# A change to a kernel

A Trainium2 kernel in raw Bass. Each change is traced through the code before it is run; then its result is given, and at the end why.

## The inputs

From the reference program:

~~~python
D_MODEL = 1024
BATCH = 1
SEQ = 256
DEPTH = 2
GRID_W = 64
CTX_LEN = 256
N_MOD = 9
SC_WIDTH = 512
SC_KSIZE = 3
ML_HEADS = 4
ML_DQK = 128
ML_DV = 256
ML_CHUNK = 64
ML_QK_W = ML_HEADS * ML_DQK
ML_V_W = ML_HEADS * ML_DV
DA_HEADS = 4
DA_HALF = 64
DA_DV = 2 * DA_HALF
DA_QK_W = DA_HEADS * 2 * DA_HALF
DA_V_W = DA_HEADS * DA_DV
Q_BLOCK = 128
ROPE_BASE = 10000.0
FFN_HIDDEN = 2816
ALPHA = (2 * DEPTH) ** 0.25
BETA = (8 * DEPTH) ** -0.25
LN_EPS = 1e-5
kernel_name = 'hybrid_conv_mlstm_diffattn_prefix_block'
_drawn_inputs = setup_inputs
def setup_inputs(seed: int = 0) -> dict:
    key = jax.random.key(seed)
    ks = iter(jax.random.split(key, 32))
    def nrm(shape, s):
        return jax.random.normal(next(ks), shape, jnp.float32) * s
    n_in = sum(mixer_split_sizes())
    f_off = 3 * SC_WIDTH + 2 * ML_QK_W + 2 * ML_V_W + 2 * ML_HEADS
    forget_bias = jnp.tile(jnp.linspace(3.0, 6.0, ML_HEADS, dtype=jnp.float32), 2)
    return {
        'x': nrm((BATCH, SEQ, D_MODEL), 1.0),
        'c': nrm((BATCH, D_MODEL), 1.0),
        'ctx': nrm((BATCH, CTX_LEN, D_MODEL), 1.0),
        'c_ctx': nrm((D_MODEL,), 1.0),
        'w_ada': nrm((DEPTH, D_MODEL, N_MOD * D_MODEL), 0.5 * D_MODEL ** -0.5),
        'b_ada': nrm((DEPTH, N_MOD * D_MODEL), 0.02),
        'ln_g': 1.0 + nrm((DEPTH, 3, D_MODEL), 0.02),
        'ln_b': nrm((DEPTH, 3, D_MODEL), 0.02),
        'ffn1_up': nrm((DEPTH, D_MODEL, 2 * FFN_HIDDEN), D_MODEL ** -0.5),
        'ffn1_down': nrm((DEPTH, FFN_HIDDEN, D_MODEL), BETA * FFN_HIDDEN ** -0.5),
        'ffn2_up': nrm((DEPTH, D_MODEL, 2 * FFN_HIDDEN), D_MODEL ** -0.5),
        'ffn2_down': nrm((DEPTH, FFN_HIDDEN, D_MODEL), BETA * FFN_HIDDEN ** -0.5),
        'w_in': nrm((DEPTH, D_MODEL, n_in), D_MODEL ** -0.5),
        'b_in': nrm((DEPTH, n_in), 0.02).at[:, f_off:f_off + 2 * ML_HEADS].add(forget_bias),
        'conv_w': nrm((DEPTH, SC_KSIZE, SC_WIDTH), SC_KSIZE ** -0.5),
        'w_sc': nrm((DEPTH, SC_WIDTH, D_MODEL), BETA * SC_WIDTH ** -0.5),
        'w_ml': nrm((DEPTH, ML_V_W, D_MODEL), BETA * ML_V_W ** -0.5),
        'w_da': nrm((DEPTH, DA_V_W, D_MODEL), BETA * DA_V_W ** -0.5),
        'w_o': nrm((DEPTH, D_MODEL, D_MODEL), BETA * D_MODEL ** -0.5),
        'lam_q1': nrm((DEPTH, DA_HALF), 0.1),
        'lam_k1': nrm((DEPTH, DA_HALF), 0.1),
        'lam_q2': nrm((DEPTH, DA_HALF), 0.1),
        'lam_k2': nrm((DEPTH, DA_HALF), 0.1),
        'da_norm_g': 1.0 + nrm((DEPTH, DA_DV), 0.02),
    }
def setup_inputs(seed=0):
    import zlib
    import numpy as np
    out = dict(_drawn_inputs(seed))
    spreads = {}
    factors = {'lam_q1': 3.371, 'lam_k1': 8.0, 'lam_q2': 8.0, 'lam_k2': 8.0, 'da_norm_g': 45.346}
    for name, (base, spread) in spreads.items():
        noise = np.random.default_rng([zlib.crc32(name.encode()), seed]).standard_normal(out[name].shape)
        drawn = base * np.exp(spread * noise) if base else spread * noise
        out[name] = jnp.asarray(drawn.astype(out[name].dtype))
    for name, factor in factors.items():
        out[name] = (out[name] * factor).astype(out[name].dtype)
    return out
~~~

## The kernel

This version passes the check below. Parts that the changes do not touch are left out, as marked.

~~~python
import math
import numpy as np
import concourse.bass as bass
from concourse import mybir
F32 = mybir.dt.float32
F32R = mybir.dt.float32r
ACT = mybir.ActivationFunctionType
ALU = mybir.AluOpType
AXX = mybir.AxisListType.X
P = 128
D = 1024
KD = D // P
SEG = 256
TOK = 2 * SEG
TT = TOK // P
# ... lines 16 to 21 left out
HEADS = 4
# ... lines 23 to 34 left out
BLOCK = 4 * P
# ... lines 36 to 82 left out
def before(n, count, first=1):
# ... lines 84 to 111 left out
def proj_order(layer):
    order = [("mq", i) for i in range(4)] + [("cg", 0), ("sx", 0), ("sb", 0), ("cg", 1)]
    for n in range(12):
        order.append(("mk", n) if n < 4 else ("mv", n - 4))
# ... lines 116 to 119 left out
    order += [("sx", 1), ("sb", 1), ("ml_gates", 0), ("cg", 2)]
    fill = [("dq", 0), ("sx", 2), ("sb", 2), ("cg", 3), ("dk", 0),
            ("dq", 1), ("sx", 3), ("sb", 3), ("dk", 1), ("mo", 0),
# ... lines 123 to 129 stand in the diff
        order += [("ml_h", h, 2), ("ml_h", h, 3), ("ml_t", h)] + fill[4:5]
        del fill[0:5]
    order += [("rope", 0), ("rope", 4), ("mo", 7), ("rope", 1), ("rope", 5), ("ysplit", 0), ("ysplit", 1)]
# ... lines 133 to 135 left out
    return order
def evacuation_order(order, layer, vector):
    order = list(order)
# ... lines 139 to 145 stand in the diff
    return order
ORDERS = [proj_order(layer) for layer in range(DEPTH)]
ROPES = [step[1] for step in ORDERS[0] if step[0] == "rope"]
EVAC_ENGINE = {"mq": "act", "mk": "dve", "mv": "dve", "cg": "act", "sx": "dve", "sb": "dve",
               "mo": "act", "dv": "dve", "dq": "act", "dk": "act"}
VALUES = {"mv": 0, "dv": 2}
# ... lines 152 to 154 left out
    for step in order:
        if step[0] in EVAC_ENGINE:
# ... lines 157 to 163 left out
def attention_units(layer):
    tiles = range(2 if layer == DEPTH - 1 else 0, TT)
    return [(head, t, range(2 if t < 2 else 4)) for head in range(HEADS) for t in tiles], 16 * layer
def units_of_head(layer):
    return len(attention_units(layer)[0]) // HEADS
def head_parts(layer, p):
    parts = {}
    for head in range(1, HEADS):
# ... lines 172 to 177 left out
        for t in range(TT):
# ... lines 179 to 186 left out
    order = []
# ... lines 188 to 217 left out
PLANS, PROJ_R, PROJ_A, PROJ_D = zip(*(proj_plan(order) for order in ORDERS))
# ... lines 219 to 226 left out
SCORE_ML = (6, 7, 2, 3)
NUMERATOR = ((6, 7), (2, 3))
def bases():
    out, r, a, d = {}, 0, 4, 4
    for layer in range(DEPTH):
# ... lines 232 to 239 left out
BASES, CHUNKS = bases()
# ... lines 241 to 255 left out
    before = LATE // RAW - 1 if slot < RAW else 0
    return (slot, 16 * (before + (r - LATE) // RAW_LATE + 1) + 16 * step // RAW_LATE * i,
            r - RAW_LATE + 1 + step * i)
def segments(s, n, t0):
    if n == 0:
        found = [(max(s * P, t0), TOK)]
    elif s >= 2:
        found = [(SEG, (s + 1) * P)]
    else:
        found = [(0, (s + 1) * P), (SEG, TOK)] if t0 == 0 else [(SEG, TOK)]
        if t0 == 0 and s == 1:
            found = [(0, TOK)]
    return found, (s if s * P >= t0 else None)
KEYS = {("f", 0): [0], ("f", 1): [0, 1], ("f", 2): [0, 1, 2], ("f", 3): [0, 1, 2, 3],
        ("b", 0): [0, 1], ("b", 1): [1], ("b", 2): [0, 1, 2, 3], ("b", 3): [0, 1, 3]}
def build(nc, x, c, ctx, c_ctx, w_ada, b_ada, ln_g, ln_b, ffn1_up, ffn1_down, ffn2_up, ffn2_down,
          w_in, b_in, conv_w, w_sc, w_ml, w_da, w_o, lam_q1, lam_k1, lam_q2, lam_k2, da_norm_g,
          consts, out):
    spot, low = [16512], [1152]
    def at(name, shape, dtype, offset=None):
        size = int(np.prod(shape[1:])) * 4
        if offset is None:
            offset = spot[0]
            spot[0] += (size + 31) // 32 * 32
        return nc.alloc_sbuf_tensor_at(name, shape, dtype, offset=offset)
    def below(name, shape, dtype):
        offset = low[0]
        low[0] += int(np.prod(shape[1:])) * 4
        assert low[0] <= 16512, low[0]
        return at(name, shape, dtype, offset)
    ada_acc = below("ada_acc", [P, 2, BLOCK], F32)
    fold = below("fold", [P, FOLDS, P], F32)
    value_bias = below("value_bias", [P, 3 * BLOCK], F32)
    fold_out = nc.dram_tensor("fold_out", (P, 2 * BLOCK), F32)
    h = at("h", [P, KD, TOK], F32)
    u_at = spot[0]
# ... lines 292 to 297 left out
    ident, mask_f, mask_b = con[:, 0:128], con[:, 128:256], con[:, 256:384]
    mean_w = con[:, 384:512]
    rope_cos, rope_sin = con[:, 512:768], con[:, 768:1024]
    cols = at("cols", [P, 4, P], F32)
# ... lines 302 to 308 stand in the diff
    mod_b = at("mod_b", [P, KD, 2], F32)
    res_g = at("res_g", [P, KD], F32)
    res_b = at("res_b", [P, KD], F32)
    gate = at("gate", [P, KD, 2], F32)
# ... lines 313 to 320 left out
    region = spot[0] = (spot[0] + P - 1) // (2 * P) * (2 * P) + P
    spot[0] += 96 * 1024
    scr = [at(f"scr{i}", [P, TOK], F32) for i in range(6)]
    assert spot[0] <= 229368, spot[0]
    KB = 1024
    ada_in_up = at("ada_in_up", [P, 2, 2 * BLOCK], F32, region + 88 * KB)
    ada_in_down = at("ada_in_down", [P, 2, 2 * BLOCK], F32, region + 96 * KB)
    g = at("g", [P, 2, KF, TOK], F32R, region)
    g_hi, g_lo = g[:, 0], g[:, 1]
    x_in = at("x_in", [P, TT, D], F32, region)
# ... lines 331 to 344 left out
    shift_row = at("shift_row", [P, D], F32, region + 92 * KB)
    head_rows = at("head_rows", [P, HEADS], F32R)
    ysc_hi = at("ysc_hi", [P, 4, TOK], F32R, region)
# ... lines 348 to 354 stand in the diff
    xt = at("xt", [P, 2, TOK], F32, region + 37 * KB + KB // 2)
# ... lines 356 to 361 stand in the diff
    dav = at("dav", [P, TT, HEADS, P], F32, region + 48 * KB)
    yda_hi = at("yda_hi", [P, 4, TOK], F32R, region)
    yda_lo = at("yda_lo", [P, 4, TOK], F32R, region + 8 * KB)
# ... lines 365 to 367 left out
    oda = at("oda", [P, TT, HEADS, P], F32, region + 64 * KB)
    ssq = at("ssq", [P, TT, HEADS], F32, region + 72 * KB)
# ... lines 370 to 379 left out
    qt = at("qt", [P, HEADS, TOK], F32, region + 80 * KB)
    kt = at("kt", [P, HEADS, TOK], F32, region + 88 * KB)
    qt_low = at("qt_low", [P, HEADS, TOK], F32R, region + 80 * KB)
    kt_low = at("kt_low", [P, HEADS, TOK], F32R, region + 88 * KB)
    qk_hi = at("qk_hi", [P, HEADS, 2, TOK], F32R, region + 64 * KB)
    low_round = at("low_round", [P, TOK], F32R, 1152)
# ... lines 386 to 424 left out
        own = slice(k * P, (k + 1) * P)
# ... lines 426 to 430 left out
        own = slice(seg.start + k % 2 * P, seg.start + (k % 2 + 1) * P)
# ... lines 432 to 440 left out
    ps = [nc.alloc_psum_tensor(f"ps{i}", [P, 512], F32) for i in range(8)]
# ... lines 442 to 444 left out
    def sem(name):
        return nc.alloc_semaphore(name)
    const_in, x_landed, rows_in, lam_landed, gate_in, wg_landed = (
        sem(n) for n in ("const_in", "x_landed", "rows_in", "lam_landed", "gate_in", "wg_landed"))
    ident_in, const_rest = sem("ident_in"), sem("const_rest")
    raw_in = [sem(f"raw_in{i}") for i in range(RAW_LATE + len(FIRST_SLOT))]
    stage_in = [[sem(f"stage_in{b}_{j}") for j in range(4)] for b in range(4)]
    cs_split, stage_hi_done, stage_lo_done, stage_used = (
        sem(n) for n in ("cs_split", "stage_hi_done", "stage_lo_done", "stage_used"))
    zeroed = sem("zeroed")
    rows_turned, cols_ready, cs_ready, lam_dot, lam_exp = (
        sem(n) for n in ("rows_turned", "cols_ready", "cs_ready", "lam_dot", "lam_exp"))
    x_turned, hi_done, lo_done, chunk_used, evac_act, evac_dve = (
        sem(n) for n in ("x_turned", "hi_done", "lo_done", "chunk_used", "evac_act", "evac_dve"))
    ada_copied, ada_done, ada_ev, g_hi_done, g_ready, sum_done = (
        sem(n) for n in ("ada_copied", "ada_done", "ada_ev", "g_hi_done", "g_ready", "sum_done"))
    ada_in = [sem(f"ada_in{i}") for i in range(2)]
    ada_mul, ada_turned, ada_totalled = (sem(n) for n in ("ada_mul", "ada_turned", "ada_totalled"))
    acc_stored, fold_landed, fold_half, fold_done = (
        sem(n) for n in ("acc_stored", "fold_landed", "fold_half", "fold_done"))
    ln_pivot, ln_pivot_out, ln_cent, ln_sq, ln_added, ln_rest = (
        sem(n) for n in ("ln_pivot", "ln_pivot_out", "ln_cent", "ln_sq", "ln_added", "ln_rest"))
    ln_cols, ln_mean, ln_var, ln_std, ln_inverse, ln_spread, ln_xn, half_done = (
        sem(n) for n in ("ln_cols", "ln_mean", "ln_var", "ln_std", "ln_inverse", "ln_spread", "ln_xn", "half_done"))
    u_first_done, u_whole_done = sem("u_first_done"), sem("u_whole_done")
    first_in = [sem(f"first_in{q}") for q in range(4)]
    first_hi, first_lo, first_mod = (sem(n) for n in ("first_hi", "first_lo", "first_mod"))
    cols_mod, u_hi_done, u_ready, h_ready = (sem(n) for n in ("cols_mod", "u_hi_done", "u_ready", "h_ready"))
    yf_ready, y_hi_done, y_ready = (sem(n) for n in ("yf_ready", "y_hi_done", "y_ready"))
    bias_landed, v_summed, rot_done, rope_done = (sem(n) for n in ("bias_landed", "v_summed", "rot_done", "rope_done"))
    wg_ready, mg_done, gate_act, gate_dve, gate_turn = (
# ... lines 476 to 481 stand in the diff
    sc_ready, smax_ready, p_ready, wgt_ready, wgt_turned, wt_ready, o_ready, o_copied, o_sq = (
        sem(n) for n in ("sc_ready", "smax_ready", "p_ready", "wgt_ready", "wgt_turned", "wt_ready",
                         "o_ready", "o_copied", "o_sq"))
    o_std, o_scaled, o_turned, yda_f, yda_h, yda_ready = (
        sem(n) for n in ("o_std", "o_scaled", "o_turned", "yda_f", "yda_h", "yda_ready"))
    ada_summed = sem("ada_summed")
    z_part, z_sum, z_hi_done, z_ready = (sem(n) for n in ("z_part", "z_sum", "z_hi_done", "z_ready"))
    gate_abs = sem("gate_abs")
    out_turned, out_ready, out_done = (sem(n) for n in ("out_turned", "out_ready", "out_done"))
    rows_landed, h_scaled, ln_factor, tail_scaled, tail_summed, tail_ready = (
        sem(n) for n in ("rows_landed", "h_scaled", "ln_factor", "tail_scaled", "tail_summed", "tail_ready"))
    wg_cleared, rest_added = sem("wg_cleared"), sem("rest_added")
    extra_ready, up_cols, up_spread, up_moved, up_scaled = (
        sem(n) for n in ("extra_ready", "up_cols", "up_spread", "up_moved", "up_scaled"))
    delta, inverse_std = scr[5][:, 0:SEG], scr[5][:, SEG:TOK]
    dve_chain = sem("dve_chain")
    act_chain = sem("act_chain")
# ... lines 499 to 504 left out
    def t0_of(layer, x_only=True):
        return SEG if layer == DEPTH - 1 and x_only else 0
# ... lines 507 to 509 left out
        layer, i = (n - 1) // 3, (n - 1) % 3
# ... lines 511 to 518 left out
    def branch_done(n, k, order):
        layer, i = (n - 1) // 3, (n - 1) % 3
        return BASES[layer, ("down0", "wo", "down1")[i]][2] + branch_index(n, k, order) + 1
# ... lines 522 to 530 left out
    def query_tiles(layer, head, t=None):
        t0, n = t0_of(layer), units_of_head(layer)
        if head == 0 or layer == DEPTH - 1:
            return slice(t0, TOK), 16 * layer + n * (head + 1), n
# ... lines 535 to 540 stand in the diff
        n = count - 1 if peel_last else count
        if peel_first:
            body(0)
        with eng.Fori(int(peel_first), n) as i:
# ... lines 545 to 554 left out
    def nth_out(layer, head, t):
        n = TT - t0_of(layer) // P
        return (HEADS * TT if layer else 0) + n * head + max(0, t - (TT - n))
    def proj_done(layer, n):
        kind, i = NTH_PROJ[n]
        _, _, a, d = PLANS[layer][kind, i]
        _, a0, d0 = BASES[layer, "proj"]
# ... lines 562 to 565 left out
    def gate_free(layer, n):
        if n < 4:
            return proj_done(layer, CH_PROJ - 4 + n)
        step = GATE_CHUNKS[layer][n - 4]
        _, a0, d0 = BASES[layer, "gate"]
# ... lines 571 to 575 left out
    for layer in range(DEPTH):
# ... lines 577 to 584 left out
    def _(sp):
# ... lines 586 to 593 left out
        def slab_load(i):
            b, j = SLABS[i]
            sp.dma_start(stage[:, i, :].rearrange("p (k n) -> p k n", k=2),
                         ada_v[0, :, 2 * j:2 * j + 2, b * BLOCK:(b + 1) * BLOCK]).then_inc(stage_in[b][j], 16)
# ... lines 598 to 618 left out
        def ada_load(stage2, block, j, layer, first_column):
            wait(sp, ada_mul, 16 * (block - 4) + 4 * j - 4)
            sp.dma_start(stage2[:, j % 2, :].rearrange("p (k n) -> p k n", k=2),
                         ada_v[layer, :, 2 * j:2 * j + 2, bass.ds(first_column, BLOCK)]).then_inc(ada_in[j % 2], 16)
# ... lines 623 to 633 left out
        def up(layer, f):
# ... lines 635 to 673 left out
            if f == 0:
                wait(sp, chunk_used, BASES[layer, "up0"][0])
# ... lines 676 to 702 left out
        def mixer(layer):
            base = BASES[layer, "proj"][0]
            src = w_in[layer].rearrange("(k p) n -> p k n", p=P)
            for step in ORDERS[layer]:
# ... lines 707 to 716 left out
                if step == ("mq", 3):
# ... lines 718 to 720 left out
                    for kind, n in (("mv", 2), ("dv", 1)):
                        first, col = VALUES[kind] * BLOCK, in_col(SEC[kind])
                        sp.dma_start(value_bias[:, first:first + n * BLOCK],
                                     b_in[layer, col:col + n * BLOCK].partition_broadcast(P)).then_inc(bias_landed, 16)
# ... lines 725 to 742 left out
        for layer in range(DEPTH):
# ... lines 744 to 754 left out
    def _(pe):
# ... lines 756 to 1056 left out
        def proj(layer, step):
# ... lines 1058 to 1060 left out
            if n >= 4:
                earlier = [m for m in range(n) if PROJ_BANK[m] == PROJ_BANK[n]]
                pe.wait_ge(*proj_done(layer, earlier[-1]))
                if n > BESIDE_ML[-1]:
                    pe.wait_ge(hsum_ready, nth_out(layer, HEADS - 1, TT - 1) + 1)
# ... lines 1066 to 1070 left out
        def values(layer, step):
# ... lines 1072 to 1076 left out
            if part == 0 and kind == "dv":
                pe.wait_ge(hsum_ready, nth_out(layer, HEADS - 1, TT - 1) + 1)
            for t in range(TT):
# ... lines 1080 to 1089 left out
                if part == 3 and t < TT - 1:
# ... lines 1091 to 1100 left out
        def gates_turn(layer):
            pe.wait_ge(gate_dve, layer + 1)
            for t in range(TT):
                m = pe.transpose(ps[7][:, t * P:(t + 1) * P], gt[0][:, t * P:(t + 1) * P], ident)
            m.then_inc(gate_turn, 1)
        def ml_scores(layer, head, s):
            t0 = t0_of(layer)
            u = HEADS * layer + head
            if s == 0:
                pe.wait_ge(evac_dve, BASES[layer, "proj"][2] + PLANS[layer]["mv", 7][3] + 1)
# ... lines 1111 to 1118 left out
                wait(pe, hsum_ready, nth_out(layer, head, 0))
# ... lines 1120 to 1122 left out
            out, keys = ps[SCORE_ML[s]][:, ts:TOK], slice(s * P, (s + 1) * P)
            q_hi, k_hi = ml_rounded(head)
            pe.matmul(out, k_hi[:, keys], q_hi[:, ts:TOK], start=True, stop=False)
            pe.matmul(out, k_hi[:, keys], qt_low[:, head, ts:TOK], start=False, stop=False)
            pe.matmul(out, kt_low[:, head, keys], q_hi[:, ts:TOK], start=False, stop=True).then_inc(s_ready, 1)
        def turn_h(layer, head, t):
            if t < t0_of(layer) // P:
                return
            nt = nth_out(layer, head, t)
# ... lines 1132 to 1134 left out
            m.then_inc(h_turned, 1)
        def ml_numerator(layer, head, t):
            first = t0_of(layer) // P
# ... lines 1138 to 1151 stand in the diff
            head, t, keys = units[v]
            wait(pe, p_ready, 2 * (u0 + v))
            pe.wait_ge(q_ready, u0 + v + 1)
            if v % units_of_head(layer) == 0:
                pe.wait_ge(k_ready, HEADS * layer + head + 1)
            if v == 0:
                pe.wait_ge(evac_dve, BASES[layer, "proj"][2] + PLANS[layer]["dv", 3][3] + 1)
            own = slice(t * P - query_place(layer, head), (t + 1) * P - query_place(layer, head))
            for j in range(2):
                out, moving = ps[SCORE_BANK + j][:, 0:len(keys) * P], keys_of(head, j)[:, 0:len(keys) * P]
# ... lines 1162 to 1170 left out
        def outputs(layer, v):
            units, u0 = attention_units(layer)
            head, _, keys = units[v]
            pe.wait_ge(wt_ready, u0 + v + 1)
            wait(pe, o_copied, u0 + v)
            for k in keys:
                m = pe.matmul(ps[OUT_BANK][:, 0:P], wgt_t[:, k * P:(k + 1) * P], dav[:, k, head, :],
                              start=(k == keys[0]), stop=(k == keys[-1]))
            m.then_inc(o_ready, 1)
        def attention_outputs(layer):
# ... lines 1181 to 1183 left out
            for head in range(HEADS):
                pe.wait_ge(o_scaled, HEADS * layer + head + 1)
                for t in range(t0_of(layer) // P, TT):
                    m = pe.transpose(ps[TURN_O_BANK[head]][:, t * P:(t + 1) * P], oda[:, t, head, :], ident)
                m.then_inc(o_turned, 1)
        def gated_chunk(layer, step):
            kind, k = step
            base = BASES[layer, "gate"][0]
            n = GATE_CHUNKS[layer].index(step)
            t = slice(t0_of(layer), TOK)
# ... lines 1194 to 1247 left out
        for layer in range(DEPTH):
# ... lines 1249 to 1254 left out
    def _(act):
# ... lines 1256 to 1262 left out
        def split(r, slot, place, kn=KD):
# ... lines 1264 to 1267 left out
            act.activation(hi, whole, ACT.Copy).then_inc(hi_done, 1)
# ... lines 1269 to 1275 left out
        def place_x(tiles):
            for d in tiles:
                act.wait_ge(x_turned, d + 1)
                act.activation(h[:, d, :], ps[d % 4][:, :], ACT.Copy).then_inc(evac_act, 1)
        def stage_high(splits):
            for n in splits:
# ... lines 1282 to 1289 left out
                act.activation(stage_parts(n)[0], stage[:, STAGE_SPLITS[n], :], ACT.Copy).then_inc(stage_hi_done, 1)
# ... lines 1291 to 1350 left out
        def squares(n, ks, order=0):
# ... lines 1352 to 1366 left out
        def pivot_out(n):
            t = slice(norm_t0(n), TOK)
            act.wait_ge(ln_pivot, n)
            act.activation(scr[3][:, t], ps[6][:, t], ACT.Copy, scale=KD / pivot_tiles(n)).then_inc(ln_pivot_out, 1)
# ... lines 1371 to 1375 left out
        def up(layer, f):
# ... lines 1377 to 1380 left out
            def deferred(i):
                for q in range(4):
# ... lines 1383 to 1386 left out
                    act.activation(up_col[:, q, :], ps[q][:, SEG:WIDE], ACT.Copy).then_inc(up_cols, 1)
                    if opening:
                        ahead(base, q, i, 4)
                        act.wait_ge(ln_spread, segs_before(n) + 1)
                        act.activation(inverse_std, spread_of[0][:, SEG:TOK], ACT.Copy).then_inc(up_spread, 1)
# ... lines 1392 to 1402 left out
            def deferred_high(p, e):
                act.wait_ge(evac_dve, d0 + 1 + p)
                act.activation(g_hi[:, p, lat], scr[2 + e][:, lat], ACT.Copy).then_inc(g_hi_done, 1)
# ... lines 1406 to 1491 left out
        def split_y(y, src, hi, k, t0):
            act.wait_ge(yf_ready, y + 1)
            act.activation(hi[:, k, t0:TOK], src[:, t0:TOK], ACT.Copy).then_inc(y_hi_done, 1)
        def proj(layer, step):
# ... lines 1496 to 1511 left out
            if kind == "cg":
# ... lines 1513 to 1515 left out
                if i:
                    act.wait_ge(evac_dve, d0 + PLANS[layer]["sx", i - 1][3] + 1)
# ... lines 1518 to 1522 left out
            else:
                act.wait_ge(s_ready, TT * (HEADS * layer + i + 1))
# ... lines 1525 to 1537 left out
        def ml_gates(layer):
            act.wait_ge(gate_turn, layer + 1)
            turned = ps[7][:, :].rearrange("p (t n) -> p t n", t=TT)
            act.activation(am[:, :, :], turned, ACT.Copy).then_inc(gate_act, 1)
            act.activation(nam[:, :, :], turned[:, :, 0:64], ACT.Copy, scale=-1.0).then_inc(gate_act, 1)
            act.activation(em[:, :, :], turned[:, :, 64:128], ACT.Exp, scale=-1.0).then_inc(gate_act, 1)
        def ml_scores(layer, head, s):
            t0 = t0_of(layer)
            u = HEADS * layer + head
# ... lines 1547 to 1550 left out
            for n in range(2):
                v = 2 * s + n
                row = 32 * n + head
                found, diag = segments(s, n, t0)
                wait(act, pw_ready, 8 * u + v - 1 if v >= 2 else 8 * u)
# ... lines 1556 to 1568 left out
        def ml_turned(layer, head):
            t0 = t0_of(layer)
            act.wait_ge(h_turned, nth_out(layer, head, TT - 1) + 1)
            for e in range(2):
                m = act.activation(ht[:, 2 * head + e, t0:TOK], ps[4 + e][:, t0:TOK], ACT.Copy, scale=0.5)
            m.then_inc(ht_ready, 1)
        def swap_halves(layer, i):
            kind = ("dq", i) if i < 4 else ("dk", i - 4)
            g = 8 * layer + ROPES.index(i)
            act.wait_ge(evac_act, BASES[layer, "proj"][1] + PLANS[layer][kind][2] + 1)
            if i == ROPES[0]:
                act.wait_ge(y_ready, y_number(layer, "sb", 3) + 1)
            wait(act, rope_done, g - 1)
            for q in range(4):
# ... lines 1583 to 1588 stand in the diff
            act.wait_ge(evac_act, a0 + PLANS[layer]["mq", head][2] + 1)
            if head == 0:
                act.wait_ge(ada_turned, (ADA_OF[1, "up0"] if layer else ADA_OF[0, "up1"]) - 4 +
                            (ADA_UP + ADA_DOWN[1] if layer else 0))
            q_hi, k_hi = ml_rounded(head)
            act.activation(q_hi[:, t], qt[:, head, t], ACT.Copy)
            act.wait_ge(evac_dve, d0 + PLANS[layer]["mk", head][3] + 1)
            act.activation(k_hi[:, :], kt[:, head, :], ACT.Copy).then_inc(qk_high, 1)
        def queries_high(layer, head, t=None):
# ... lines 1598 to 1607 left out
            for j, own in enumerate(HALF_ROWS):
                for rows_of in HALF_ROWS:
                    m = act.activation(qs[rows_of, j, 0, place], dqk[own, head, cols_of], ACT.Copy)
            m.then_inc(q_high, n)
        def keys_high(layer, head):
            u0, n = attention_units(layer)[1], units_of_head(layer)
            if head == 0:
                act.wait_ge(evac_dve, BASES[layer, "proj"][2] + PLANS[layer]["dv", 3][3] + 1)
            elif head == 1:
                act.wait_ge(q_ready, u0 + n)
                act.wait_ge(k_ready, HEADS * layer + 1)
            else:
                act.wait_ge(sc_ready, 2 * (u0 + n * (head - 1)))
            for j, own in enumerate(HALF_ROWS):
                m = act.activation(keys_of(head, j)[own, :], dqk[own, 4 + head, :], ACT.Copy)
# ... lines 1623 to 1632 left out
        def weights(layer, v):
# ... lines 1634 to 1639 left out
            act.activation(wgt_t[:, 0:nk], ps[TURN_BANK][:, 0:nk], ACT.Copy).then_inc(wt_ready, 1)
# ... lines 1641 to 1653 left out
        def attention_high(layer):
            t0 = t0_of(layer)
            base = BASES[layer, "gate"][0]
            act.wait_ge(chunk_used, base + GATE_CHUNKS[layer].index(("sc", KD - 1)) + 1)
            for head in range(HEADS):
                act.wait_ge(yda_f, 4 * layer + head + 1)
                act.activation(yda_hi[:, head, t0:TOK], yda_whole[:, head, t0:TOK], ACT.Copy).then_inc(yda_h, 1)
        def gated_chunk(layer, step):
            kind, k = step
            base, a0, d0 = BASES[layer, "gate"]
            n, t0 = GATE_CHUNKS[layer].index(step), t0_of(layer)
            z_first = step == ("da", KD - 1) and layer < DEPTH - 1
            if z_first:
                act.wait_ge(z_sum, KD * layer + k + 1)
                act.activation(z_hi[:, k, t0:TOK], gate_temp(step)[:, t0:TOK], ACT.Copy).then_inc(z_hi_done, 1)
# ... lines 1669 to 1687 left out
            elif kind == "da" and not z_first:
                act.wait_ge(z_sum, KD * layer + k + 1)
                act.activation(z_hi[:, k, t0:TOK], gate_temp(step)[:, t0:TOK], ACT.Copy).then_inc(z_hi_done, 1)
        def mixer(layer):
            t0 = t0_of(layer)
            for step in evacuation_order(ORDERS[layer], layer, vector=False):
                if step[0] == "mq" and layer == DEPTH - 1:
                    continue
                if step[0] in EVAC_ENGINE:
                    proj(layer, step)
                    if step[0] == "mk":
                        residual(3 * layer + 1, (2 * step[1], 2 * step[1] + 1))
                elif step[0] == "gates":
# ... lines 1701 to 1706 stand in the diff
                    ml_turned(layer, step[1])
                elif step[0] == "rope":
                    swap_halves(layer, step[1])
# ... lines 1710 to 1724 left out
            base = BASES[layer, "wo"][0]
# ... lines 1726 to 1752 left out
            else:
# ... lines 1754 to 1768 left out
                act.activation(delta, mean_of[0][:, SEG:TOK], ACT.Copy).then_inc(up_spread, 1)
# ... lines 1770 to 1791 left out
        for order in range(2):
# ... lines 1793 to 1797 left out
        for layer in range(DEPTH):
# ... lines 1799 to 1802 left out
        for layer in range(DEPTH):
# ... lines 1804 to 1816 left out
    def _(pool):
# ... lines 1818 to 1861 left out
        for layer in range(DEPTH):
            fold_sums(ADA_OF[layer, "up0"], ADA_UP)
            fold_sums(ADA_OF[layer, "down0"], ADA_DOWN[layer])
            pool.wait_ge(chunk_used, BASES[layer, "down0"][0] + 4 * KD)
# ... lines 1866 to 1883 left out
    def _(dve):
# ... lines 1885 to 1895 left out
        def split(r, slot, place, kn=KD):
# ... lines 1897 to 1899 left out
            dve.tensor_tensor(lo, whole, hi.bitcast(F32), ALU.subtract).then_inc(lo_done, 1)
# ... lines 1901 to 1914 left out
        def stage_low(n):
            hi, lo = stage_parts(n)
            dve.wait_ge(stage_hi_done, n + 1)
            dve.tensor_tensor(lo, stage[:, STAGE_SPLITS[n], :], hi.bitcast(F32), ALU.subtract).then_inc(stage_lo_done, 1)
        def first_low(q, second):
            hi, lo, whole = split_views(q, q, raw_place(q, 0)[0], KD)
            dve.wait_ge(*((hi_done, q + 1) if second else (first_hi, q + 1)))
            dve.tensor_tensor(first_half(lo, second), first_half(whole, second), first_half(hi, second).bitcast(F32),
                              ALU.subtract).then_inc(lo_done if second else first_lo, 1)
# ... lines 1924 to 2007 left out
        def low_half(n, order, item):
# ... lines 2009 to 2021 left out
            dve.tensor_tensor(u_lo[:, k, seg], whole, u_hi[:, k, seg].bitcast(F32), ALU.subtract).then_inc(u_ready, 1)
# ... lines 2023 to 2029 left out
        def extra_columns():
# ... lines 2031 to 2034 left out
            dve.tensor_tensor(b[:, :, 1], mod_b[:, :, 1], a[:, :, 1].bitcast(F32), ALU.subtract).then_inc(extra_ready, 1)
        def over(a, n):
            return a.unsqueeze(1).to_broadcast([P, n, SEG])
        def centre(n, ks):
            t = slice(norm_t0(n), TOK)
            dve.wait_ge(ln_pivot_out, n)
            for k in ks:
                dve.tensor_tensor(h[:, k, t], h[:, k, t], scr[3][:, t], ALU.subtract).then_inc(ln_cent, 1)
        def add_squares(n, ks, order=0):
# ... lines 2044 to 2069 left out
        def variance(n, order):
# ... lines 2071 to 2074 left out
            dve.tensor_tensor(own[:, 2:4], own[:, 2:4], own[:, 4:6], ALU.subtract).then_inc(ln_var, 1)
# ... lines 2076 to 2096 left out
        def all_items(n, order, taken, splits_of=None):
# ... lines 2098 to 2135 left out
        def gate_weights(layer):
# ... lines 2137 to 2141 left out
            dve.tensor_tensor(lo, whole, hi.bitcast(F32), ALU.subtract).then_inc(wg_ready, 1)
        def up(layer, f):
# ... lines 2144 to 2210 left out
            def deferred_low(p, e):
                dve.wait_ge(g_hi_done, g0 + p + 1)
                dve.tensor_tensor(g_lo[:, p, lat], scr[2 + e][:, lat], g_hi[:, p, lat].bitcast(F32),
                                  ALU.subtract).then_inc(g_ready, 1)
# ... lines 2215 to 2357 left out
        def split_y(y, src, hi, lo, k, t0):
            dve.wait_ge(y_hi_done, y + 1)
            dve.tensor_tensor(lo[:, k, t0:TOK], src[:, t0:TOK], hi[:, k, t0:TOK].bitcast(F32),
                              ALU.subtract).then_inc(y_ready, 1)
        def proj(layer, step):
# ... lines 2363 to 2374 left out
            elif kind == "sx":
                dve.wait_ge(chunk_used, base + r + 1)
                dve.wait_ge(evac_act, a0 + PLANS[layer]["cg", i][2] + 1)
# ... lines 2378 to 2397 left out
            elif kind == "mo":
                dve.wait_ge(evac_act, a0 + a + 1)
                dve.wait_ge(ht_ready, HEADS * layer + i // 2 + 1)
                dve.scalar_tensor_tensor(ht[:, i, t0:TOK], scr[i % 2][:, t0:TOK], 1.0, ht[:, i, t0:TOK],
                                         ALU.add, ALU.mult).then_inc(yf_ready, 1)
        def values(layer, step):
            kind, i = step
            base = BASES[layer, "proj"][0]
            r = PLANS[layer][step][0]
# ... lines 2407 to 2410 left out
            bias = value_bias[:, group * BLOCK:(group + 1) * BLOCK]
            dve.wait_ge(bias_landed, 32 * (layer + 1))
            for t in range(TT):
                if t < TT - 1:
# ... lines 2415 to 2417 left out
                if kind == "mv":
                    dst, n = vaug[:, t, 2 * group:2 * group + 2, 0:2 * P], 2
                else:
                    dst, n = dav[:, t, :, :], HEADS
# ... lines 2422 to 2436 left out
            return src[:, s * SEG:(s + 1) * SEG][:, ::-1]
        def gates(layer, part):
            raw_g, lf, ln1, ia, la = gt[1], gt[2], gt[3], gt[4], gt[5]
# ... lines 2440 to 2445 stand in the diff
                link(dve.tensor_scalar(lf[64:128, :], raw_g[64:128, :], 0.0, None, ALU.min))
            elif part == 1:
                dve.wait_ge(gate_act, 5 * layer + 2)
                link(dve.tensor_tensor(lf[64:128, :], lf[64:128, :], ln1[64:128, :], ALU.subtract))
# ... lines 2450 to 2453 left out
            elif part == 2:
                if layer == 0:
                    link(dve.tensor_reduce(fsum[:, 0:HEADS], ident.rearrange("p (g n) -> p n g", g=4)[:, 0:HEADS, :],
                                           AXX, ALU.add))
                    link(dve.tensor_copy(head_rows[:, :], fsum[:, 0:HEADS]))
                link(dve.memset(ones[0:64, :], 1.0))
                link(dve.tensor_tensor_scan(fsum[0:64, :], ones[0:64, :], la[0:64, :], 0.0, ALU.mult, ALU.add))
                link(dve.tensor_tensor(ia[0:64, :], ia[0:64, :], fsum[0:64, :], ALU.subtract))
                link(dve.tensor_tensor_scan(gmax[0:64, :], ones[0:64, :], ia[0:64, :], -3.0e38, ALU.mult, ALU.max))
            else:
# ... lines 2464 to 2473 left out
                dve.tensor_tensor(neg_g[32:64, :], gmax[0:32, :], neg_g[0:32, :].bitcast(F32), ALU.subtract)
                dve.tensor_tensor(neg_g[96:128, :], turned, neg_g[64:96, :].bitcast(F32), ALU.subtract
                                  ).then_inc(ng_split, 1)
        def ml_scores(layer, head, s):
            t0 = t0_of(layer)
            u = HEADS * layer + head
            for n in range(2):
                found, diag = segments(s, n, t0)
                dve.wait_ge(e_ready, 8 * u + 2 * s + n + 1)
                dve.wait_ge(s_ready, 4 * u + s + 1)
                for b, e in found:
                    m = dve.tensor_tensor(pw[:, n, s, b:e], xt[:, n, b:e], ps[SCORE_ML[s]][:, b:e], ALU.mult)
                if diag is not None:
                    link(m)
                    own = pw[:, n, s, s * P:(s + 1) * P]
                    m = dve.tensor_tensor(own, own, (mask_f, mask_b)[n], ALU.mult)
                m.then_inc(pw_ready, 1)
        def ml_numerator(layer, head, t):
            first = t0_of(layer) // P
# ... lines 2493 to 2496 left out
            nt, num = nth_out(layer, head, t), [ps[b] for b in NUMERATOR[t % 2]]
            dve.wait_ge(num_ready, nt + 1)
# ... lines 2499 to 2506 left out
            link(dve.reciprocal(small[:, 8:10], small[:, 6:8]))
            if nt >= 2:
                dve.wait_ge(h_turned, nt - 1)
# ... lines 2510 to 2515 stand in the diff
            q_hi, k_hi = ml_rounded(head)
            dve.tensor_tensor(qt_low[:, head, t], qt[:, head, t], q_hi[:, t].bitcast(F32), ALU.subtract)
            dve.tensor_tensor(kt_low[:, head, :], kt[:, head, :], k_hi[:, :].bitcast(F32), ALU.subtract
                              ).then_inc(qk_ready, 1)
        def queries_low(layer, head, t=None):
# ... lines 2521 to 2523 left out
            for j, own in enumerate(HALF_ROWS):
                for rows_of in HALF_ROWS:
                    m = dve.tensor_tensor(qs[rows_of, j, 1, place], dqk[own, head, cols_of],
                                          qs[own, j, 0, place].bitcast(F32), ALU.subtract)
            m.then_inc(q_ready, n)
        def keys_low(layer, head):
            dve.wait_ge(k_high, HEADS * layer + head + 1)
            for j, own in enumerate(HALF_ROWS):
                m = dve.tensor_tensor(keys_of(head, j)[HALF_ROWS[1 - j], :], dqk[own, 4 + head, :],
                                      keys_of(head, j)[own, :].bitcast(F32), ALU.subtract)
# ... lines 2534 to 2561 left out
        def head_scales(layer):
            first = t0_of(layer) // P
# ... lines 2564 to 2569 left out
        def attention_low(layer):
# ... lines 2571 to 2577 left out
            def low(head):
                dve.wait_ge(yda_h, 4 * layer + head + 1)
                dve.tensor_tensor(yda_lo[:, head, t0:TOK], yda_whole[:, head, t0:TOK],
                                  yda_hi[:, head, t0:TOK].bitcast(F32), ALU.subtract).then_inc(yda_ready, 1)
# ... lines 2582 to 2589 left out
        def gated_chunk(layer, step):
            kind, k = step
            base, a0, d0 = BASES[layer, "gate"]
            n, t = GATE_CHUNKS[layer].index(step), slice(t0_of(layer), TOK)
# ... lines 2594 to 2619 left out
            for own in (k - 1, k) if last else (k,):
                dve.wait_ge(z_hi_done, KD * layer + own + 1)
                dve.tensor_tensor(z_lo[:, own, t], gate_temp((kind, own))[:, t], z_hi[:, own, t].bitcast(F32),
                                  ALU.subtract).then_inc(z_ready, 1)
# ... lines 2624 to 2627 left out
        def mixer(layer):
            t0 = t0_of(layer)
            for step in evacuation_order(ORDERS[layer], layer, vector=True):
# ... lines 2631 to 2634 left out
                elif step[0] in EVAC_ENGINE:
                    proj(layer, step)
                elif step[0] == "ysplit":
                    split_y(y_number(layer, "mo", step[1]), ht[:, step[1], :], yml_hi, yml_lo, step[1], t0)
                elif step[0] in ("q_low", "k_low"):
# ... lines 2640 to 2645 stand in the diff
                    (ml_scores if step[0] == "ml_s" else ml_numerator)(layer, *step[1:])
                elif step[0] == "rope":
                    rope(layer, step[1])
            for step in GATE_ORDERS[layer]:
# ... lines 2650 to 2664 left out
            base, _, d0 = BASES[layer, "wo"]
# ... lines 2666 to 2788 left out
        for layer in range(DEPTH):
# ... lines 2790 to 2827 left out
~~~

## The check

Each version is built for the chip and then run in the instruction-level simulator with its race detector on. The run must end, and the outputs must be finite and agree with the reference within bounds. A version can fail by a data race, a semaphore race, a deadlock, NaN or inf, wrong values, a read of memory that it has not written, or a refusal by the build. The simulator fills memory that was never written with NaN and refuses most reads of bytes that still belong to an earlier tile. The race detector takes semaphore waits and drains, with what follows from them, as order. Queue order serves between TensorE's matmuls and transposes, except in the row-tile case below; on another engine it does not order a compute instruction's write after an earlier compute instruction's read, whatever the distance. It also counts as data races, when nothing orders them, two engines on one PSUM bank and 32-partition quadrant, reads included; two matmuls from different row tiles of one tiling mode into one bank and quadrant; and two Pool instructions in which different Q7 cores both read or both write the same 16 partitions, the cores being counted from each operand's start partition. A wait on an engine's compute instruction covers its earlier compute instructions. Most reads of SBUF or PSUM bytes last written under another tensor's name are refused, padding included.

## Change 1, to the kernel above

~~~diff
--- before.py
+++ after.py
@@ -123,7 +123,7 @@
             ("dq", 2), ("mo", 1), ("mo", 2), ("mo", 3), ("dk", 2),
             ("dq", 3), ("mo", 4), ("mo", 5), ("dk", 3), ("mo", 6)]
     for h in range(HEADS):
-        order += [("ml_s", h, s) for s in range(TT)] + fill[0:2]
+        order += [("ml_v", h)] + [("ml_s", h, s) for s in range(TT)] + [("ml_p", h)] + fill[0:2]
         order += [("ml_n", h, 0), ("ml_n", h, 1)] + fill[2:3] + [("qk_high", h + 1)] * (h + 1 < HEADS)
         order += [("ml_h", h, 0), ("ml_n", h, 2), ("ml_h", h, 1), ("ml_n", h, 3)] + fill[3:4]
         order += [("qk_low", h + 1)] * (h + 1 < HEADS)
@@ -139,7 +139,7 @@
     for h in range(HEADS):
         if layer == DEPTH - 1:
             s3 = order.index(("ml_s", h, 3))
-            order[s3], order[s3 + 1] = order[s3 + 1], order[s3]
+            order[s3:s3 + 3] = order[s3 + 2:s3 + 3] + order[s3:s3 + 2]
         elif vector:
             n0 = order.index(("ml_n", h, 0))
             order[n0 - 1:n0 + 2] = order[n0:n0 + 2] + order[n0 - 1:n0]
@@ -302,7 +302,7 @@
     mods = at("mods", [P, DEPTH * MODT, 2], F32)
     cs = at("cs", [P, KD, 2], F32)
     ada_acc1 = at("ada_acc1", [P, BLOCK], F32)
-    ada_round = nc.alloc_sbuf_tensor_at("ada_round", [P, BLOCK], F32R, offset=spot[0] - 4 * BLOCK)
+    ada_round = at("ada_round", [P, BLOCK], F32R, spot[0] - 4 * BLOCK)
     ada_row = ada_acc1[0:16, :]
     ada_total = at("ada_total", [P, 4, 2], F32)
     mod_a = at("mod_a", [P, KD, 2], F32)
@@ -348,7 +348,10 @@
     ysc_lo = at("ysc_lo", [P, 4, TOK], F32R, region + 8 * KB)
     yml_hi = at("yml_hi", [P, 8, TOK], F32R, region + 16 * KB)
     yml_lo = at("yml_lo", [P, 8, TOK], F32R, region + 32 * KB)
-    vaug = at("vaug", [P, TT, HEADS, 257], F32, region + 16 * KB)
+    vaug = at("vaug", [P, TT, HEADS, 258], F32, region + 16 * KB)
+    vaug_low = at("vaug_low", [P, TT, HEADS, 258], F32R, region + 16 * KB)
+    vaug_hi = at("vaug_hi", [P, TT, 258], F32R, 1152 + 3 * KB)
+    pw_b3 = at("pw_b3", [P, SEG], F32R, 1152 + 2 * KB)
     neg_g = at("neg_g", [P, TOK], F32R, region + 32 * KB + KB // 2)
     am = at("am", [P, TT, P], F32, region + 34 * KB + KB // 2)
     em = at("em", [P, TT, 64], F32, region + 36 * KB + KB // 2)
@@ -356,6 +359,7 @@
     hs = at("hs", [P, 2, SEG], F32, region + 41 * KB + KB // 2)
     hf = at("hf", [P, SEG], F32, region + 43 * KB + KB // 2)
     pw = at("pw", [P, 2, TT, TOK], F32, region + 48 * KB)
+    pw_low = at("pw_low", [P, 2, TT, TOK], F32R, region + 48 * KB)
     nam = at("nam", [P, TT, 64], F32, region + 44 * KB + KB // 2)
     cgt, cv = scr[0], scr[1]
     zpad = at("zpad", [P, 2, SEG + 2], F32, region + 45 * KB + KB // 2)
@@ -476,6 +480,7 @@
         sem(n) for n in ("wg_ready", "mg_done", "gate_act", "gate_dve", "gate_turn"))
     ng_split = sem("ng_split")
     qk_high, qk_ready = sem("qk_high"), sem("qk_ready")
+    pv_high, pv_split = sem("pv_high"), sem("pv_split")
     q_high, q_ready, k_high, k_ready = (sem(n) for n in ("q_high", "q_ready", "k_high", "k_ready"))
     ng_ready, s_ready, e_ready, pw_ready = (sem(n) for n in ("ng_ready", "s_ready", "e_ready", "pw_ready"))
     num_ready, hsum_ready, h_turned, ht_ready = (sem(n) for n in ("num_ready", "hsum_ready", "h_turned", "ht_ready"))
@@ -535,6 +540,16 @@
         return slice(t0 + t * P, t0 + (t + 1) * P), 16 * layer + n * head + t + 1, 1
     def query_place(layer, head):
         return t0_of(layer) if layer == DEPTH - 1 and head % 2 else 0
+    def pw_hi(n, s, b, e):
+        if n == 0 and s == 0:
+            return ada_round[:, b:e]
+        if n == 0:
+            return pw_low[:, 0, TT - s, b - s * P:e - s * P]
+        if s == 0:
+            return pw_low[:, 1, 3, b - SEG:e - SEG] if b >= SEG else pw_low[:, 1, 2, b:e]
+        if s == 1:
+            return low_round[:, b:e]
+        return pw_low[:, 1, 2, b - P:e - P] if s == 2 else pw_b3[:, b - SEG:e - SEG]
     def ml_rounded(head):
         return (qk_hi[:, head, 0, :], qk_hi[:, head, 1, :]) if head else (ada_round, low_round)
     def run(eng, count, body, peel_first=False, peel_last=False):
@@ -1138,14 +1153,18 @@
             if t < first:
                 return
             u = HEADS * layer + head
-            pe.wait_ge(pw_ready, 8 * (u + 1))
+            pe.wait_ge(pv_split, 9 * (u + 1))
             if t > first + 1:
                 pe.wait_ge(hsum_ready, nth_out(layer, head, t) - 1)
+            own = slice(t * P, (t + 1) * P)
             for n, w in enumerate("fb"):
                 keys = KEYS[w, t]
+                out = ps[NUMERATOR[t % 2][n]][:, 0:258]
                 for s in keys:
-                    m = pe.matmul(ps[NUMERATOR[t % 2][n]][:, 0:257], pw[:, n, s, t * P:(t + 1) * P], vaug[:, s, head, :],
-                                  start=(s == keys[0]), stop=(s == keys[-1]))
+                    rounded = pw_hi(n, s, t * P, (t + 1) * P)
+                    pe.matmul(out, rounded, vaug_hi[:, s, :], start=(s == keys[0]), stop=False)
+                    pe.matmul(out, rounded, vaug_low[:, s, head, :], start=False, stop=False)
+                    m = pe.matmul(out, pw_low[:, n, s, own], vaug_hi[:, s, :], start=False, stop=(s == keys[-1]))
             m.then_inc(num_ready, 1)
         def scores(layer, v):
             units, u0 = attention_units(layer)
@@ -1583,6 +1602,18 @@
                 m = act.activation(scr[2 + g % 2][32 * q:32 * q + 32, 0:SEG],
                                    dqk[32 * (q ^ 1):32 * (q ^ 1) + 32, i, SEG:TOK], ACT.Copy)
             m.then_inc(rot_done, 1)
+        def ml_values(layer, head):
+            act.wait_ge(evac_dve, BASES[layer, "proj"][2] + PLANS[layer]["mv", 7][3] + 1)
+            if head:
+                act.wait_ge(num_ready, nth_out(layer, head, t0_of(layer) // P))
+            act.activation(vaug_hi[:, :, :], vaug[:, :, head, :], ACT.Copy).then_inc(pv_high, 1)
+        def ml_weights(layer, head):
+            for s in range(TT):
+                for n in range(2):
+                    act.wait_ge(pw_ready, 8 * (HEADS * layer + head) + 2 * s + n + 1)
+                    for b, e in segments(s, n, t0_of(layer))[0]:
+                        m = act.activation(pw_hi(n, s, b, e), pw[:, n, s, b:e], ACT.Copy)
+                    m.then_inc(pv_high, 1)
         def ml_high(layer, head):
             base, a0, d0 = BASES[layer, "proj"]
             t = slice(t0_of(layer), TOK)
@@ -1701,6 +1732,8 @@
                     gates(layer, step[1])
                 elif step[0] == "ml_s":
                     ml_scores(layer, *step[1:])
+                elif step[0] in ("ml_v", "ml_p"):
+                    (ml_values if step[0] == "ml_v" else ml_weights)(layer, step[1])
                 elif step[0] == "qk_high":
                     ml_high(layer, step[1])
                 elif step[0] == "ml_t":
@@ -2440,6 +2473,7 @@
             ones, fsum, gmax, top = gt[6], gt[7], gt[2], gt[0]
             if part == 0:
                 dve.memset(vaug[:, :, :, 256:257], 1.0)
+                dve.memset(vaug[:, :, :, 257:258], 0.0)
                 dve.wait_ge(gate_act, 5 * layer + 1)
                 link(dve.tensor_scalar(ln1[64:128, :], raw_g[64:128, :], -1.0, None, ALU.mult))
                 dve.tensor_tensor(ln1[64:128, :], raw_g[64:128, :], ln1[64:128, :], ALU.max).then_inc(gate_abs, 1)
@@ -2510,6 +2544,18 @@
             link(dve.tensor_scalar(hf[:, :], num[0][:, 0:256], small[:, 8:9], None, ALU.mult))
             dve.scalar_tensor_tensor(hs[:, t % 2, :], num[1][:, 0:256], small[:, 9:10], hf[:, :],
                                      ALU.mult, ALU.add).then_inc(hsum_ready, 1)
+        def ml_values(layer, head):
+            dve.wait_ge(pv_high, 9 * (HEADS * layer + head) + 1)
+            dve.tensor_tensor(vaug_low[:, :, head, :], vaug[:, :, head, :], vaug_hi[:, :, :].bitcast(F32), ALU.subtract
+                              ).then_inc(pv_split, 1)
+        def ml_weights(layer, head):
+            for s in range(TT):
+                for n in range(2):
+                    dve.wait_ge(pv_high, 9 * (HEADS * layer + head) + 2 * s + n + 2)
+                    for b, e in segments(s, n, t0_of(layer))[0]:
+                        m = dve.tensor_tensor(pw_low[:, n, s, b:e], pw[:, n, s, b:e], pw_hi(n, s, b, e).bitcast(F32),
+                                              ALU.subtract)
+                    m.then_inc(pv_split, 1)
         def ml_low(layer, head):
             t = slice(t0_of(layer), TOK)
             dve.wait_ge(qk_high, HEADS * layer + head + 1)
@@ -2640,6 +2686,8 @@
                     (queries_low if step[0] == "q_low" else keys_low)(layer, *step[1:])
                 elif step[0] == "gates":
                     gates(layer, step[1])
+                elif step[0] in ("ml_v", "ml_p"):
+                    (ml_values if step[0] == "ml_v" else ml_weights)(layer, step[1])
                 elif step[0] == "qk_low":
                     ml_low(layer, step[1])
                 elif step[0] in ("ml_s", "ml_n"):
~~~

### Trace

1. Hunks in order.
   - `proj_order`: each head gains `("ml_v", h)` before its four `ml_s` steps and `("ml_p", h)` after them, ahead of `fill[0:2]`.
   - `evacuation_order`, last layer: the three steps `ml_s 3, ml_p, dq` become `dq, ml_s 3, ml_p`.
   - `ada_round` goes through `at` at the same offset.
   - `vaug` widens to 258. New names: `vaug_low`, `vaug_hi` (1152+3 KB), `pw_b3` (1152+2 KB), `pw_low` (over `pw`).
   - New semaphores `pv_high`, `pv_split`, and the place function `pw_hi`.
   - PE numerator: waits `pv_split`, three F32R matmuls per key tile, 258 columns in `NUMERATOR` banks.
   - ACT `ml_values`/`ml_weights` write the high parts; their dispatch.
   - DVE memset of column 257; DVE `ml_values`/`ml_weights` write the low parts; their dispatch.

2. Sizes. `vaug` takes 4·4·258·4 = 16512 bytes from region+16384, ending at region+32896; `neg_g` starts at region+33280. `vaug_hi` takes 4·258·4 = 4128 bytes, 4224 to 8352. `pw_b3` takes 1024 bytes, 3200 to 4224. `low_round` takes 1152 to 3200. These three are disjoint. They lie over `ada_acc` (1152 to 5248) and the start of `fold`. All explicit offsets leave `spot` unmoved. 258 fp32 columns are 1032 bytes, inside one 2 KiB bank.

3. Do the `pw_hi` places hit live low parts? With t0 = 0:
   - n=0: s=0 goes to `ada_round` 0..512. s=1 goes to slot [0,3] columns 0..384, whose own data is 384..512. s=2 goes to slot [0,2] 0..256, own data 256..512. s=3 goes to slot [0,1] 0..128, own data 128..512.
   - n=1: s=0 has (0,128) in slot [1,2] 0..128 and (256,512) in slot [1,3] 0..256. s=2 goes to slot [1,2] 128..256, own data 256..384. s=1 fills `low_round`. s=3 has (256,512) in `pw_b3`, with slot [1,3] own data also 256..512.
   All are disjoint. With t0 = 256 the ranges are subsets. `KEYS` read only those: b, t=2, s=2 reads 128..256 of slot [1,2]; f, t=3, s=3 reads 0..128 of slot [0,1]. No unwritten read there.

4. Names. `pw` is written by DVE as `pw`, read by ACT and DVE as `pw`, then overwritten as `pw_low`, which PE reads. The next head rewrites `pw` before reading it. `vaug` head columns go the same way, and column 257 gets its memset in `gates` part 0 on each layer. `vaug_hi` is written whole before DVE and PE read it. The names close.

5. Counts. Per head `pv_high` gets 1 + 8 = 9. DVE waits 9u+1, then 9u+2s+n+2: for u=0, s=0, n=0 that is 2, and for s=3, n=1 it is 9. `pv_split` also gets 9, and PE waits 9(u+1). The ACT waits on `pw_ready` are 8u+1 to 8u+8, matching one increment per (s, n). The single producer of each semaphore keeps them monotone.

6. Reuse across heads. ACT `ml_values` for head 1 waits `num_ready` for all of head 0's outputs, so `vaug_hi` is free. DVE has passed `num_ready` for head 0's last `ml_n` before it writes head 1's `pw`, so ACT's `pw_ready` wait covers PE's readings of the high places too.

7. Do `ada_round` and `low_round` have another reader inside head 0? `ml_rounded(0)` returns `(ada_round, low_round)`. PE `ml_scores` for head 0 reads `q_hi[:, ts:TOK]` from `ada_round` and `k_hi[:, keys]` from `low_round`, for every s from 0 to 3. So both remain live until the matmuls of s=3 complete, at `s_ready` = 4. Heads 1 to 3 use `qk_hi` at region+64 KB, clear of `pw`.

8. What has ACT seen when `ml_weights(0, 0)` starts? The first trip, s=0 n=0, is `act.wait_ge(pw_ready, 1)`, then `act.activation(pw_hi(0, 0, 0, 512), ...)`, a write to all of `ada_round`. `pw_ready` 1 comes from DVE after `dve.wait_ge(s_ready, 1)`: the scores of s=0 only. ACT's own preceding `ml_scores` waits are larger: at s=3, n=1, v=7 it waits `pw_ready` 6. That is DVE's s=2, n=1, which stood behind `s_ready` 3. Value 7 is the first that implies `s_ready` 4.

9. So PE's s=3 matmuls may still read `ada_round` (queries of s=3, key tile 384..512) while ACT writes it. The second place is the same: s=1, n=1 writes `low_round` 0..512 after `pw_ready` 4, and s=3 reads `k_hi[:, 384:512]` there.

10. Might another ACT wait close it? `act.wait_ge(s_ready, TT * (HEADS * layer + i + 1))` stands in ACT `proj` in an `else` branch whose kind is partly left out; it fits `dq`. In layer 1 `evacuation_order` puts `dq 0` ahead of `ml_s 3` and `ml_p`, so `s_ready` 4(u+1) would be seen before the writes. In layer 0 no reordering applies to ACT: the order is `ml_s 0..3, ml_p, dq 0`, so that wait comes after the writes. Lines 1547 to 1550 of ACT `ml_scores` are left out. DVE waits `e_ready` and `s_ready` separately, so the printed exponent path has no need of the scores.

11. Could DVE's side order it? DVE's s=3 product waits `s_ready` 4 and gives `pw_ready` 7, but ACT waits for 7 only at `ml_weights` s=3, after both writes. PE queue order binds nothing on ACT, and the Trainium skill's overview says engines are independent and synchronise only through semaphores.

12. The `fold`/`ada_acc` overlay: `ml_high` head 0 waits `ada_turned` on ACT. Where `("qk_high", 0)` stands is left out (lines 116 to 119), though PE's scores need its result. The later writers after the mixer are in left-out lines; nothing printed shows a fault.

13. Deadlock check. ACT `ml_p` needs `pw_ready` up to 8, which needs DVE `ml_s` for s=3 and ACT's e values issued earlier. DVE `ml_p` follows its own `ml_s`. PE numerators follow. In layer 1, `dq 0` waits for scores s=3, which do not need ACT's `ml_s 3` on the printed lines. No cycle is seen.

14. Forecast: places, names, counts and sizes hold. The open access is in layer 0, head 0: ACT's writes to `ada_round` and `low_round` are ordered only behind `s_ready` 3, while PE's s=3 score matmuls read both. A race detector that goes by waits would report it on any schedule, unless a left-out ACT wait covers it. A data race is expected.

Verdict before the run: it fails with a data race (chance of passing: 23 in 100).

### Result

The version failed with a data race.

~~~text
RaceCondition: Single-core race (core 0)
WRITE(ada_round_63) without proper synchronization with prior op READ(ada_round_63) which is PE instruction #2631, but this WRITE is only synchronized with PE instructions through #2628.
Prior Instruction I-3927 :  PE Matmult out=[dt.float32@ps3_set+256:[[512, 128], [1, 256]]] in=[dt.float32r@ada_round_63_set+256:[[512, 128], [1, 256]], dt.float32r@kt_low_150_set+384:[[2048, 128], [1, 128]]] start_tensor_calc=False stop_tensor_calc=True tile_size=(128, 128) tile_position=(0, 0)  update:S[s_ready]++1
Current Instruction I-14007 : ACT Activation wait:S[pw_ready]>=1 out=[dt.float32r@ada_round_63_set:[[512, 128], [1, 512]]] in=[dt.float32@pw_118_set:[[4096, 128], [1, 512]], 0, 1, 0] func=ActivationFunctionType.Copy  update:S[pv_high]++1
~~~

## Trying a fix

Steps 8 to 10 found it: ACT's write of `ada_round` behind `pw_ready` >= 1 is synchronized with PE only through #2628, while #2631 is the `kt_low` score matmul of s=3. The order needed is `s_ready` 4 before head 0's first high write; one wait ahead of the loop also covers `low_round`.

~~~diff
--- before.py
+++ after.py
@@ -1609,4 +1609,5 @@
             act.activation(vaug_hi[:, :, :], vaug[:, :, head, :], ACT.Copy).then_inc(pv_high, 1)
         def ml_weights(layer, head):
+            act.wait_ge(s_ready, TT * (HEADS * layer + head + 1))
             for s in range(TT):
                 for n in range(2):
~~~

PE gives one `s_ready` per key tile on the last of three matmuls, so 4(u+1) covers every reader of `ada_round` and `low_round` in that head. No deadlock is added: the later wait for `pw_ready` 8(u+1) already implies this count, and PE's scores need nothing that ACT issues between the two waits. The remaining risk is a hidden second fault, chiefly `vaug_hi` and `pw_b3` over `ada_acc` and `fold`, whose users are mostly left out, or the later use of `ada_round`. That keeps the chance moderate to good. Chance of passing: 77 in 100.

The patched version passed the check.

The pass confirms that the added `s_ready` wait cures the race; it was not run on a chip. The forecast's "covers every reader" of both buffers goes too far: the numerators read them again through `pw_hi`, after the writes. The wait orders more than the fault needs: no high copy of the weights starts before the scores of `s` = 3 are complete, in heads 1 to 3 as well, where the scores read `qk_hi` and not the two buffers.

## Why change 1 failed

The rule that decides is the stated check's: between two engines only semaphore waits and drains, with what follows from them, count as order.

Before the change the numerators read `pw` itself, and the printed mixer code wrote `ada_round` and `low_round` only in `ml_high` for head 0, ahead of the scores that read them.

A chip is exposed too: the Trainium skill's overview says the engines run in parallel and synchronise only through semaphores, so a late PE could read weight data as queries.

The trace in hindsight. The forecast was right, and by the true cause. Step 8 decided it, by counting what ACT had seen of the scores. Step 10 rightly placed the `s_ready` wait in ACT `proj` after the writes in layer 0, though it rested on a partly left-out branch. The failing run settles the doubt over the left-out opening of ACT `ml_scores`: no wait there orders the scores of `s` = 3. The message names only `ada_round`; the second place of step 9, `low_round`, follows from the same count and stands behind the same wait in the patched version. Step 12 rested on left-out lines, and the passing run found no fault in that overlay.

To carry over. When a change gives a scratch buffer a second use, and its new writer runs on another engine than the last reader of the first use, check that the writer's waits, directly or through a third engine, reach that reader's final increment and do not stop one trip short of it.
